# A change to a kernel

A Trainium2 kernel in raw Bass for eight cores. Each change is traced through the code before it is run; then its result is given, and at the end why.

## The inputs

From the reference program:

~~~python
D_MODEL = 1024
BATCH = 8
SEQ = 2048
DEPTH = 1
HEAD_DIM = 64
DIL_CONFIGS = ((128, 1), (512, 4), (2048, 16))
DIL_HEADS = 8
DIL_WIDTH = DIL_HEADS * HEAD_DIM
DIL_BLOCK = 64
NA_HEADS = 8
NA_WIDTH = NA_HEADS * HEAD_DIM
NA_ROWS_MAX = 8
NA_COLS = 16
GRID_W = 64
MEM_LEN = 256
MEM_HEADS = 4
MEM_HEAD_DIM = 128
MEM_WIDTH = MEM_HEADS * MEM_HEAD_DIM
ROPE_THETA = 500000.0
ROPE_DIM = HEAD_DIM // 4
N_BRANCH = 3
BRANCH_WIDTH = 512
EPS = 1e-6
NEG = -1e30
kernel_name = 'hybrid_dilated_neighbourhood_memory_block'
def setup_inputs(seed: int = 0) -> dict:
    key = jax.random.key(seed)
    ks = jax.random.split(key, 14)
    f32 = jnp.float32
    n_in = int(sum(_in_sizes()))
    def nrm(k, shape, scale):
        return jax.random.normal(k, shape, f32) * scale
    return {
        'x': nrm(ks[0], (BATCH, SEQ, D_MODEL), 1.0),
        'mem': nrm(ks[1], (BATCH, MEM_LEN, D_MODEL), 1.0),
        'pre_norm': 1.0 + nrm(ks[2], (DEPTH, D_MODEL), 0.05),
        'w_in': nrm(ks[3], (DEPTH, D_MODEL, n_in), D_MODEL ** -0.5),
        'merge_bias': nrm(ks[4], (DEPTH, N_BRANCH, D_MODEL), 0.1),
        'na_rpb': nrm(ks[5], (DEPTH, NA_HEADS, 2 * NA_ROWS_MAX - 1, 2 * NA_COLS - 1), 0.1),
        'mem_norm': 1.0 + nrm(ks[6], (DEPTH, D_MODEL), 0.05),
        'w_mem_kv': nrm(ks[7], (DEPTH, D_MODEL, 2 * MEM_WIDTH), D_MODEL ** -0.5),
        'w_branch_a': nrm(ks[8], (DEPTH, BRANCH_WIDTH, D_MODEL), BRANCH_WIDTH ** -0.5),
        'w_branch_b': nrm(ks[9], (DEPTH, BRANCH_WIDTH, D_MODEL), BRANCH_WIDTH ** -0.5),
        'w_branch_c': nrm(ks[10], (DEPTH, BRANCH_WIDTH, D_MODEL), BRANCH_WIDTH ** -0.5),
        'w_out': nrm(ks[11], (DEPTH, D_MODEL, D_MODEL), D_MODEL ** -0.5),
        'post_norm': 1.0 + nrm(ks[12], (DEPTH, D_MODEL), 0.05),
    }
~~~

## The kernel

This version passes the check below. Parts that the changes do not touch are left out, as marked.

~~~python
import numpy as np
import ml_dtypes
import concourse.bass as bass
import concourse.mybir as mybir
from concourse.bass_utils import run_bass_kernel_spmd
F32 = mybir.dt.float32
BF16 = mybir.dt.bfloat16
AF = mybir.ActivationFunctionType
ALU = mybir.AluOpType
S = 2048
D = 1024
NIN = 11264
DILS = (1, 4, 16)
OFF_B = 4608
OFF_CQ = 6144
AORD = ((0, 2, 1), (0, 2, 1))
OFF_GA = 6656
OFF_GB = 7168
OFF_GC = 7680
OFF_ML = 8192
EPS = 1e-6
NEG = -9984.0
NW = 8
NX = 8
NXO = 6
NON = 3
NPB = 4
NFIN = 3
NE = 23
NP = 12
SB, NB, DB = 2, 0, 1
DENSE = (4, 5, 6, 7)
MPAIR = ((4, 5), (6, 7), (2, 3), (0, 1))
def na_blocks():
    def seg(b, t, u0, u1, x):
        d0 = 2 * t - (8 * b + u0)
        return (t, u0, u1 - u0 + 1, (6 - d0) if x else (17 - d0))
# ... lines 38 to 61 left out
def band_steps(g):
    dil = DILS[g]
    L = S // dil
# ... lines 65 to 92 left out
    def __init__(self, engine):
        self.engine = engine
        self.passed = {}
    def wait_ge(self, sem, value):
        if value > self.passed.get(id(sem), 0):
            self.engine.wait_ge(sem, value)
            self.passed[id(sem)] = value
class Plan:
    def __init__(self):
        self.jobs = []
# ... lines 103 to 123 left out
        self.nd_free = (0, 0)
    def count(self, what, by=1):
        self.n[what] = self.n.get(what, 0) + by
        return self.n[what]
    def now(self, what):
        return self.n.get(what, 0)
    def add(self, kind, **at):
        at["kind"] = kind
        self.jobs.append(at)
        return at
    def turn(self, what, n):
        v = self.ring.get(what, 0)
        self.ring[what] = v + 1
        return v % n
    def later(self, slots, f):
        self.waiting.append([slots, f])
    def tick(self):
        due = [w for w in self.waiting if w[0] <= 1]
        self.waiting = [[s - 1, f] for s, f in self.waiting if s > 1]
        for _, f in due:
            f()
    def bank(self, hold=False):
        while True:
            b = DENSE[self.bank_ring % len(DENSE)]
            self.bank_ring += 1
            if b not in self.held:
                break
        if hold:
            self.held.add(b)
        return b
    def allow(self, limit, after=None):
        self.limit = limit
        self.issue(after)
    def issue(self, after=None):
        while self.issued < min(len(self.specs), self.limit) and self.free:
            j = self.issued
            s = self.slot[j] = self.free.pop(0)
            self.uses[s] += 1
            self.loaded[j] = 16 * self.uses[s]
            self.add("wload", spec=j, slot=s, freed=self.freed[s], after=after)
            self.issued += 1
    def weights(self, name):
        j = self.idx[name]
        assert j < self.issued, (name, j, self.issued)
        return dict(spec=j, slot=self.slot[j], loaded=self.loaded[j])
    def release(self, name, what="dg"):
        s = self.slot[self.idx[name]]
        self.free.append(s)
        self.freed[s] = (what, self.now(what))
        self.issue()
def build():
    nc = bass.Bass("TRN2", target_bir_lowering=False)
    def din(name, shape, dt=F32):
        return nc.dram_tensor(name, list(shape), dt, kind="ExternalInput").ap()
# ... lines 178 to 187 left out
    rpbg = din("rpbg", [128, 8, NE * 64])
# ... lines 189 to 191 left out
    out = nc.dram_tensor("out", [S, D], F32, kind="ExternalOutput").ap()
    scr_a = nc.dram_tensor("scr_a", [2, S], F32).ap()
    scr_f = nc.dram_tensor("scr_f", [NFIN, 1024], F32).ap()
    def sb(name, shape, dt):
        return nc.sbuf_tensor(name, list(shape), dt).__enter__()
# ... lines 197 to 217 left out
    psall = nc.psum_tensor("psall", [128, 8 * 512], F32).__enter__()
    arena = sb("arena", [128, 75264 // 2], BF16)
    def at(off, size, dt):
        v = arena[:, off // 2:(off + size) // 2]
        return v if dt is BF16 else v.bitcast(dt)
    def bank(i):
        return psall[:, i * 512:(i + 1) * 512]
# ... lines 225 to 253 left out
    def sem(name):
        return nc.semaphore(name).__enter__()
# ... lines 256 to 258 left out
    s_w = [sem("w_loaded%d" % i) for i in range(NW)]
    s_wb = sem("wb_loaded")
    s_rp = [sem("rp_loaded%d" % i) for i in range(2)]
# ... lines 262 to 267 left out
    S_ = {k: sem(k) for k in ("dg", "aev", "dev", "pa", "sc", "exp", "mask", "pv", "ae", "de", "arec", "frec", "rm",
# ... lines 269 to 277 left out
    P = Plan()
    def spec(name, ap, nch):
        P.idx[name] = len(P.specs)
        P.specs.append((ap, nch))
    def spec_in(name, c0):
        spec(name, w_in[:, c0:c0 + 256], 8)
# ... lines 284 to 314 left out
    P.allow(1)
    def group_start(kind, wname, hold=False, **a_):
        b = P.bank(hold)
        fa, fd = P.emptied[b]
        return dict(g=kind, w=P.weights(wname), bank=b, fa=fa, fd=fd, **a_)
    def group_done(j, aev=False, dev=False):
        j["dg"] = P.count("dg")
        P.held.discard(j["bank"])
        j["aev"] = P.count("aev") if aev else 0
        j["dev"] = P.count("dev") if dev else 0
        P.emptied[j["bank"]] = (j["aev"], j["dev"])
    subs = [(hf, g, jj) for hf in range(2) for g in AORD[hf] for jj in range(2)]
    def v_half(wname, slot, kp, u, tok, tiles, last, st):
        def f():
            if u == 0:
                st["j"] = group_start("v", wname, True, slot=slot, kp=kp, tok=[])
            j = st["j"]
            j["tok"].append(tok)
            P.add("mm", j=j, u=u, tiles=tiles)
            if u == 1:
                group_done(j, aev=True)
                j["vfree"] = P.v_free.get((slot, kp), 0)
                P.v_ready[slot, kp] = j["aev"]
                P.add("ev", j=j)
                if last:
                    P.release(wname)
        return f
    def v_halves(pi, kp):
        hf, g = pi // 3, AORD[pi // 3][pi % 3]
        dil = DILS[g]
        nbt = S // dil // 128
        st = {}
        l = []
        for u in range(2):
            r, mb = (2 * kp + u) // nbt, (2 * kp + u) % nbt
            t0 = dil * 128 * mb + r
            l.append(v_half("A%d%dv" % (hf, g), pi % 2, kp, u, (t0, dil), (t0 // 128, 1) if dil == 1 else (0, 16),
                            kp == 7, st))
        return l
    def v_group(pi, kp):
        l = v_halves(pi, kp)
        return lambda: (l[0](), l[1]())
    def vB_group(hf, kp):
        st = {}
        l = [v_half("B%dv" % hf, hf, kp, u, (128 * (2 * kp + u), 1), (0, 16), kp == 7, st) for u in range(2)]
        return lambda: (l[0](), l[1]())
    def qk_group(w, which, tb):
        if w < 12:
            hf, g, jj = subs[w]
            wname, dil = "A%d%d%s" % (hf, g, "qk"[which]), DILS[g]
        else:
            wname, dil, jj = "B%d%s" % ((w - 12) // 2, "qk"[which]), 1, (w - 12) % 2
        def f():
            j = group_start("qk", wname, jj=jj, which=which, tb=tb, slot=w % 3, dil=dil, free=P.qk_free.get(w % 3, 0))
            P.add("mm", j=j, u=0, tiles=(4 * tb, 4))
            group_done(j, aev=True)
            P.qk_ready[w, which, tb] = j["aev"]
            P.add("ev", j=j)
            if jj == 1 and tb == 3:
                P.release(wname)
        return f
    rot_of = [None, None]
    def rope_gather(w, which):
        i = P.turn("rot", 2)
        k = P.count("rot")
        r = dict(w=w, which=which, slot=w % 3, i=i, k=k, use=(k + 1) // 2, aev=P.qk_ready[w, which, 3],
                 g=subs[w][1], back=rot_of[i])
        r["back_n"] = 32 * P.count("back%d%d" % (r["slot"], which))
        rot_of[i] = r
        P.qk_ready[w, which] = r
        P.add("gather", j=r)
        return r
    def rope_chain(w, which, d1=2, d2=3):
        def f():
            r = rope_gather(w, which)
            P.later(d1, lambda: P.add("rot", j=r))
            P.later(d2, lambda: P.add("scatter", j=r))
        return f
    def both(a_, b_):
        return lambda: (a_(), b_())
    def qk_groups(w, which):
        l = [qk_group(w, which, tb) for tb in range(4)]
        if w < 12:
            l[3] = both(l[3], rope_chain(w, which))
        return l
    def km_chunk(hp):
        def f():
            j = group_start("km", "KM%d" % hp, hp=hp)
            P.add("mm", j=j, u=0, tiles=None)
            group_done(j, aev=True)
            P.n["km%d" % hp] = j["aev"]
            P.n["mem_dg"] = j["dg"]
            P.add("ev", j=j)
            P.release("KM%d" % hp)
        return f
    def vm_chunk(mt):
        def f():
            j = group_start("vm", "VM0", mt=mt, w2=P.weights("VM1"))
            P.add("mm", j=j, u=0, tiles=None)
            group_done(j, aev=True)
            P.n["vm"] = j["aev"]
            P.n["mem_dg"] = j["dg"]
            P.add("ev", j=j)
            if mt == 1:
                P.release("VM0")
                P.release("VM1")
        return f
    def gate_chunk(kind, jp, tb):
        wname = "G%s%d" % (kind, jp // 2)
        def f():
            j = group_start("gate" + kind, wname, jp=jp, tb=tb)
            P.add("mm", j=j, u=0, tiles=(4 * tb, 4))
            group_done(j, aev=True, dev=True)
            j["i"] = P.turn("gt", 2)
            j["free"] = P.gt_free[j["i"]]
            P.n["z%s%d_%d" % (kind, jp, tb)] = j["dev"]
            if kind == "A":
                j["pa"] = P.n["z_pa%d" % tb] = P.count("pa")
                j["za"] = P.now("za%d" % jp)
                P.gt_free[j["i"]] = (j["dev"], j["pa"])
            else:
                j["acc_pa"] = P.now("za%d" % (2 + jp // 2))
                P.gt_free[j["i"]] = (j["dev"], 0)
            P.add("ev", j=j)
            if jp % 2 == 1 and tb == 3:
                P.release(wname)
        return f
    qc_ready = {}
    qc_free = {}
    def cq_chunk(h, tb):
        wname = "CQ%d" % (h // 2)
        i = (4 * h + tb) % 4
        def f():
            j = group_start("cq", wname, h=h, tb=tb, i=i)
            P.add("mm", j=j, u=0, tiles=(4 * tb, 4))
            group_done(j, aev=True)
            j["qcfree"] = qc_free.get(i, 0)
            j["mem_dg"] = P.now("mem_dg")
            qc_ready[i] = j["aev"]
            P.add("ev", j=j)
            if h % 2 == 1 and tb == 3:
                P.release(wname)
        return f
    def bias_piece(pair, n):
        k = P.count("eb")
        i = (k - 1) % 2
        P.add("bias", pair=pair, w0=NP * (n // 2), w1=(NP, NE)[n // 2], h=n % 2, k=k, i=i, use=(k + 1) // 2, mask=P.now("mask_of%d" % (pair - 2)))
    def a_final(hf, jj):
        k = P.count("afin")
        r = dict(hf=hf, jj=jj, k=k, de=P.now("de"), sq=18)
        P.add("aden", j=r)
        P.later(1, lambda: P.add("arec", j=r))
        def prods():
            r["pa"] = P.count("pa", 4)
            P.n["za%d" % (2 * hf + jj)] = r["pa"]
            P.add("aprod", j=r)
        P.later(2, lambda: P.add("aback", j=r))
        P.later(4, prods)
    pend_pv = []
    def drain_pv(keep):
        while len(pend_pv) > keep:
            pend_pv.pop(0)()
    def step(**a_):
        j = dict(n=P.count("sc"), ip=P.turn("p", NPB), **a_)
        j["pfree"] = P.p_free[j["ip"]]
        return j
    def att_items(w):
        hf, g, jj = subs[w]
        vslot = (w // 2) % 2
        first_g = AORD[hf][0] == g
        last_g = AORD[hf][2] == g
        dil = DILS[g]
        steps, blocks, mi = band_steps(g)
        segs_of = {}
        for si, st in enumerate(steps):
            for ti, t in enumerate(st):
                for sg in t[4]:
                    segs_of.setdefault(sg[0], []).append((si, ti))
        pv_steps = [[] for _ in range(len(steps) + 1)]
        for bi, lst in segs_of.items():
            for (si, ti) in lst:
                tgt = si
                if bi > 0 and si == max(v_[0] for v_ in segs_of[bi - 1]) and dil == 1:
                    tgt = si + 1
                pv_steps[tgt].append((bi, si, ti))
        ptile = {}
        def s_part(si):
            st = steps[si]
            j = step(slot=w % 3, w=w, mms=[t[:4] for t in st], back=[P.qk_ready[w, which]["back_n"] for which in range(2)],
                     lo=st[0][3], hi=st[-1][3] + st[-1][2], mi=mi)
            P.qk_free[w % 3] = j["n"]
            ptile[si] = j
            P.add("score", j=j)
            def mask():
                j["mask"] = P.count("mask")
                P.add("mask", j=j)
            return mask
        def evict(bi, b0, bw, pv, last):
            r = dict(bi=bi, b0=b0, bw=bw, dil=dil, jj=jj, first=first_g, pv=pv, acc_pa=P.now("za%d" % jj) if hf else 0)
            if first_g:
                r["ae"] = P.count("ae", 2)
            else:
                r["ae"] = P.now("ae")
                r["de_before"] = P.now("de")
                r["de"] = P.count("de", 2)
            P.nd_free = (P.now("ae"), P.now("de"))
            P.add("acc", j=r)
            if last and last_g:
                P.later(1, lambda: a_final(hf, jj))
        def pv_part(si):
            work = sorted(pv_steps[si])
            for bi in sorted({v_[0] for v_ in work}):
                its = [(a, b) for (v_, a, b) in work if v_ == bi]
                allsegs = segs_of[bi]
                mms = []
                need_v = need_m = 0
                n = P.count("pv")
                for (s_, t_) in its:
                    kt, q0, nq, scol, segs = steps[s_][t_]
                    (_, bc, off, m_) = [v_ for v_ in segs if v_[0] == bi][0]
                    sj = ptile[s_]
                    mms.append((sj["ip"], kt, bc, scol + off, m_, (s_, t_) == allsegs[0], (s_, t_) == allsegs[-1]))
                    need_v = max(need_v, P.v_ready[vslot, kt // 2])
                    need_m = max(need_m, sj["mask"])
                    P.v_free[vslot, kt // 2] = n
                    P.p_free[sj["ip"]] = n
                P.add("pv", mms=mms, jj=jj, vslot=vslot, need_v=need_v, need_m=need_m, nd=P.nd_free, pv=n)
                if its[-1] == allsegs[-1]:
                    evict(bi, *blocks[bi], n, bi == len(blocks) - 1)
        n_pv = len(steps) + (1 if pv_steps[-1] else 0)
        return s_part, pv_part, len(steps), n_pv
    def run_window(w, dense):
        s_part, pv_part, nslots, n_pv = att_items(w)
        done = 0
        for n in range(nslots):
            drain_pv(1)
            mask = s_part(n)
            pend_pv.append(lambda n=n: pv_part(n))
            goal = (n + 1) * len(dense) // nslots
            half = done + max(1, (goal - done) // 2) if goal > done else done
            while done < half:
                dense[done]()
                done += 1
            mask()
            P.tick()
            while done < goal:
                dense[done]()
                done += 1
        if n_pv > nslots:
            pend_pv.append(lambda: pv_part(nslots))
    vh = [v_halves(0, kp) for kp in range(8)]
    todo = [(t + 2, vh[t // 2][t % 2]) for t in range(16)]
    for tb in range(4):
        for n, (w, which) in enumerate(((0, 0), (0, 1), (1, 0), (1, 1))):
            todo.append((4 * tb + 5 + n, qk_group(w, which, tb)))
    todo.sort(key=lambda e_: e_[0])
    for tt in range(NX):
        P.add("xload", tt=tt)
    did = 0
    AFTER = {2: 2, 4: 3, 9: 4, 12: 5, 14: 6}
    for it in range(20):
        if it < 18:
            P.add("xnorm", tt=it)
            if it + NX < 18:
                P.add("xload", tt=it + NX)
        if it in AFTER:
            P.allow(AFTER[it], after=it)
        if it == 15:
            P.allow(len(P.specs), after=15)
        if 1 <= it <= 18:
            P.add("xtrans", tt=it - 1)
        while did < len(todo) and todo[did][0] <= it:
            todo[did][1]()
            did += 1
    while did < len(todo):
        todo[did][1]()
        did += 1
    chains = []
    for w in range(2):
        rq = rope_gather(w, 0)
        chains.append(rq)
        rk = rope_gather(w, 1)
        if w == 0:
            for kp in range(6):
                v_group(1, kp)()
        for kind in ("rot", "scatter"):
            for r in (rq, rk):
                P.add(kind, j=r)
    for w in range(12):
        vl = []
        if w < 2:
            vl = [v_group(1, 6 + w)]
        elif w < 10:
            vl = [v_group(w // 2 + 1, 4 * (w % 2) + kp) for kp in range(4)]
        else:
            vl = [vB_group(0, 4 * (w % 2) + kp) for kp in range(4)]
            vl += [km_chunk(0), vm_chunk(0), vm_chunk(1)] if w == 10 else [km_chunk(1)]
        dense = qk_groups(w + 2, 0) + vl + qk_groups(w + 2, 1)
        if w == 11:
            for n in range(4):
                dense.insert(3 * n + 3, lambda n=n: bias_piece(0, n))
        run_window(w, dense)
    sc_c = float(128 ** -0.5)
    fin_free = [0] * NFIN
    fin_n = {}
    def fin(zkind, zj, tb, pv):
        i = P.turn("fin", NFIN)
        r = dict(zkind=zkind, zj=zj, tb=tb, i=i, free=fin_free[i], pv=pv, ae=P.count("ae"), de=P.count("de"),
                 z=P.n["z%s%d_%d" % (zkind, zj, tb)], frec=P.count("frec"))
        nd_ = 32 if zkind == "B" else 16
        r["back_before"] = fin_n.get(("back", i), 0)
        r["scr_n"] = fin_n[("scr", i)] = fin_n.get(("scr", i), 0) + 16
        for k in ("den", "back"):
            r[k + "_n"] = fin_n[(k, i)] = fin_n.get((k, i), 0) + nd_
        P.nd_free = (r["ae"], r["de"])
        assert r["free"] is not None
        fin_free[i] = None
        P.add("fin", j=r)
        def prod():
            fin_free[i] = P.n["z_pa%d" % tb] = P.count("pa")
            P.add("fprod", j=r)
        P.later(1, lambda: P.add("fden", j=r))
        P.later(2, lambda: (P.add("frec", j=r), P.add("fscr", j=r)))
        P.later(3, lambda: P.add("fback", j=r))
        P.later(4, prod)
    def b_items(pair, b):
        hf, jj, w = pair // 2, pair % 2, 12 + pair
        steps = nablocks[b]
        items = []
        for si, st in enumerate(steps):
            def item(si=si, st=st):
                need = max([P.qk_ready[w, 0, b]] + [P.qk_ready[w, 1, t // 4] for (t, _, _, _, _) in st])
                j = step(slot=w % 3, st=st, b=b, pair=pair, need=need, ncol=st[-1][4] + 64 * st[-1][2])
                P.qk_free[w % 3] = j["n"]
                P.add("scoreB", j=j)
                def mask():
                    j["mask"] = P.n["mask_of%d" % pair] = P.count("mask")
                    P.add("maskB", j=j)
                def pv():
                    n = P.count("pv")
                    tiles = {t // 2 for (t, _, _, _, _) in st}
                    P.add("pvB", j=j, si=si, last=si == len(steps) - 1, hf=hf, jj=jj, nd=P.nd_free, pv=n,
                          need_v=max(P.v_ready[hf, t] for t in tiles))
                    P.p_free[j["ip"]] = n
                    if si == len(steps) - 1:
                        fin("B", pair, b, n)
                return mask, pv
            items.append(item)
        return items
    def c_item(h, tb):
        def item():
            i = (4 * h + tb) % 4
            j = step(h=h, i=i, need=max(qc_ready[i], P.now("km%d" % (h // 2))))
            qc_free[i] = j["n"]
            P.add("scoreC", j=j)
            def pv():
                n = P.count("pv")
                P.add("pvC", j=j, h=h, nd=P.nd_free, pv=n, need_v=P.now("vm"))
                P.p_free[j["ip"]] = n
                fin("C", h, tb, n)
            return None, pv
        return item
    nablocks = na_blocks()
    for pair in range(4):
        w = 12 + pair
        qkl, vl, gal = [], [], []
        if pair < 2:
            qkl = qk_groups(w + 2, 0) + qk_groups(w + 2, 1)
            vl = [vB_group(1, 4 * pair + kp) for kp in range(4)]
        else:
            gal = [gate_chunk("A", 2 * (pair - 2) + n // 4, n % 4) for n in range(8)]
        for b in range(4):
            items = b_items(pair, b) + [c_item(pair, b)]
            dense = [cq_chunk(pair, b), gate_chunk("B", pair, b), gate_chunk("C", pair, b)]
            dense += qkl[2 * b:2 * b + 2] + vl[b:b + 1] + gal[2 * b:2 * b + 2]
            if pair < 3:
                dense.insert(2, lambda: bias_piece(pair + 1, b))
            done = 0
            for n, item in enumerate(items):
                drain_pv(1)
                mask, pv = item()
                pend_pv.append(pv)
                if mask is not None:
                    mask()
# ... lines 699 to 705 left out
    for nh in range(2):
        for nc4 in range(4):
            for tb in range(4):
                n = 0
                for b in range(3):
# ... lines 711 to 718 left out
                    if nh == 0 and nc4 == 0 and tb == 3 and b == 0:
                        assert not P.waiting
                    P.add("merge", nh=nh, nc4=nc4, tb=tb, b=b, n=n, ml=P.weights("ML%d%d%d" % (nh, b, nc4 // 2)),
                          wb=P.weights("WB%d" % b) if nh == 0 else None, z=P.now("z_pa%d" % tb))
# ... lines 723 to 731 left out
    def tensor_program(nc_):
        pe = Once(nc_.tensor)
        e = nc_.tensor
        def weights(w):
            pe.wait_ge(s_w[w["slot"]], w["loaded"])
            src, nch = P.specs[w["spec"]]
            return ring[w["slot"]][:, 0:nch * src.shape[1]].rearrange("p (c n) -> p c n", c=nch)
        def tokens_ready(t0, n):
            pe.wait_ge(s_hta, (t0 + n - 1) // 2 + 1)
            if t0 + n >= 2:
                pe.wait_ge(s_htd, (t0 + n) // 2)
        for a in P.jobs:
# ... lines 744 to 795 left out
            elif kind == "score":
# ... lines 797 to 800 left out
                for which in range(2):
                    pe.wait_ge(s_back[j["slot"]][which], j["back"][which])
                qT, kT = qk[j["slot"]]
                for (kt, q0, nq, scol) in j["mms"]:
# ... lines 805 to 834 left out
            elif kind == "pvB":
                j, jj = a["j"], a["jj"]
                pe.wait_ge(s_aev, a["need_v"])
                pe.wait_ge(s_mask, j["mask"])
                pe.wait_ge(s_ae, a["nd"][0])
                pe.wait_ge(s_de, a["nd"][1])
# ... lines 841 to 900 left out
        for tt in range(16):
# ... lines 902 to 914 left out
    def o_bank(tt):
        b0 = MPAIR[tt % 4][0]
        return psall[:, b0 * 512:(b0 + 2) * 512]
    def scalar_program(nc_):
# ... lines 919 to 922 left out
        for a in P.jobs:
            kind = a["kind"]
            if kind == "xnorm":
                tt, i, i3 = a["tt"], a["tt"] % NX, a["tt"] % 4
                ss, rs = stat[:, i3, 0:1], stat[:, i3, 1:2]
                act.wait_ge(s_x[i], 16 * (tt // NX + 1))
                if tt == 3:
                    act.wait_ge(s_set, 3)
                e.activation(out=sqs[i3], in_=xss[i], func=AF.Square, accum_out=ss).then_inc(s_sq, 1)
                act.wait_ge(s_sq, tt + 1)
                if tt >= 4:
                    act.wait_ge(s_rstd, tt - 3)
                e.activation(out=rs, in_=ss, func=AF.Sqrt, bias=epsT[:, 0:1], scale=1.0 / D).then_inc(s_rs, 1)
            elif kind == "xtrans" and a["tt"] % 2 == 0:
                tt = a["tt"]
                dst = hT[:, :, tt * 128:(tt + 1) * 128] if tt < 16 else memT[:, :, (tt - 16) * 128:(tt - 15) * 128]
                act.wait_ge(s_tr, tt + 1)
                e.activation(out=dst, in_=bank(SB).bitcast(BF16).rearrange("p (c t) -> p c t", c=8),
                             func=AF.Copy).then_inc(s_hta, 1)
            elif kind == "ev":
                j, g = a["j"], a["j"]["g"]
                act.wait_ge(s_dg, j["dg"])
                o = bank(j["bank"])
                if g == "v":
                    act.wait_ge(s_pv, j["vfree"])
                    e.activation(out=vAs[j["slot"]][:, 2 * j["kp"]:2 * j["kp"] + 2, :],
                                 in_=o.rearrange("p (u n) -> p u n", u=2), func=AF.Copy).then_inc(s_aev, 1)
                elif g == "qk":
                    act.wait_ge(s_sc, j["free"])
                    if j["slot"] == 2:
                        act.wait_ge(s_norm, 18)
                    dst, dil, tb = qk[j["slot"]][j["which"]], j["dil"], j["tb"]
                    if dil == 1:
                        dst = dst[:, tb * 512:(tb + 1) * 512]
                    else:
                        nm = 512 // dil
                        dst = dst.rearrange("p (r m) -> p m r", r=dil)[:, tb * nm:(tb + 1) * nm, :]
                        o = o.rearrange("p (m r) -> p m r", r=dil)
                    e.activation(out=dst, in_=o, func=AF.Copy).then_inc(s_aev, 1)
                elif g == "km":
                    e.activation(out=kmT[:, 2 * j["hp"]:2 * j["hp"] + 2, :], in_=o.rearrange("p (u n) -> p u n", u=2),
                                 func=AF.Copy).then_inc(s_aev, 1)
                elif g == "vm":
                    e.activation(out=vm[:, j["mt"], :], in_=o, func=AF.Copy).then_inc(s_aev, 1)
                elif g in ("gateA", "gateB", "gateC"):
                    act.wait_ge(s_dev, j["free"][0])
                    act.wait_ge(s_pa, j["free"][1])
                    act.wait_ge(s_rot, 24)
                    e.activation(out=gts[j["i"]], in_=o, func=AF.Tanh, scale=0.5).then_inc(s_aev, 1)
                elif g == "cq":
                    act.wait_ge(s_dg, j["mem_dg"])
                    act.wait_ge(s_sc, j["qcfree"])
                    e.activation(out=qcs[j["i"]], in_=o, func=AF.Copy).then_inc(s_aev, 1)
            elif kind in ("score", "scoreB", "scoreC"):
                j = a["j"]
                act.wait_ge(s_tr, 18)
                act.wait_ge(s_sc, j["n"])
                act.wait_ge(s_pv, j["pfree"])
                sv = psall[:, SB * 512:(SB + 2) * 512].rearrange("p (h x) -> p h x", h=2)
                lo, hi = (j["lo"], j["hi"]) if kind == "score" else (0, j["ncol"]) if kind == "scoreB" else (0, 512)
                e.activation(out=ps[j["ip"]][:, :, lo:hi], in_=sv[:, :, lo:hi], func=AF.Exp,
                             scale=sc_c if kind == "scoreC" else 0.125).then_inc(s_exp, 1)
            elif kind == "acc" and a["j"]["first"]:
                r = a["j"]
                act.wait_ge(s_norm, 18)
                act.wait_ge(s_pv, r["pv"])
                act.wait_ge(s_pa, r["acc_pa"])
                for acc, bk in ((accn, NB), (accd, DB)):
                    av, bv = block_views(acc, bk, r)
                    e.activation(out=av, in_=bv, func=AF.Copy).then_inc(s_ae, 1)
            elif kind == "bias":
                act.wait_ge(s_rp[a["i"]], 16 * a["use"])
                act.wait_ge(s_rot, 24)
                act.wait_ge(s_mask, a["mask"])
                e.activation(out=ebr[a["pair"] % 2][:, a["h"], a["w0"]:a["w1"], :],
                             in_=rps[a["i"]].rearrange("p (w q) -> p w q", q=64)[:, 0:a["w1"] - a["w0"], :],
                             func=AF.Exp).then_inc(s_eb, 1)
            elif kind == "fin":
# ... lines 1001 to 1005 left out
            elif kind == "merge":
# ... lines 1007 to 1011 left out
                e.activation(out=sgs[(n - 1) % 4], in_=bank(MPAIR[(n - 1) % 4][0]), func=AF.Sigmoid,
                             bias=mb_sb[:, b * 8 + nch:b * 8 + nch + 1]).then_inc(s_sig, 1)
        act.wait_ge(s_tt, 96)
        for tt in range(16):
# ... lines 1016 to 1022 left out
            if tt >= 2:
                act.wait_ge(s_ord, tt - 1)
            e.activation(out=stat2[:, 2 + i:3 + i], in_=stat2[:, i:i + 1], func=AF.Sqrt, bias=epsT[:, 0:1],
                         scale=1.0 / D).then_inc(s_ors, 1)
    def block_views(acc, bk, r):
        bi, b0, bw, dil, jj = r["bi"], r["b0"], r["bw"], r["dil"], r["jj"]
        if dil == 1:
            return acc[:, jj, b0:b0 + bw], bank(bk)[:, 0:bw]
        if dil == 4:
            return acc[:, jj, bi::4], bank(bk)
        return (acc[:, jj, :].rearrange("p (m r) -> p r m", r=16)[:, 4 * bi:4 * bi + 4, :],
                bank(bk).rearrange("p (r m) -> p r m", r=4))
    def vector_program(nc_):
# ... lines 1036 to 1038 left out
        e.memset(epsT[:, :], EPS).then_inc(s_set, 1)
        for a in P.jobs:
            kind = a["kind"]
            if kind == "xnorm":
# ... lines 1043 to 1071 left out
            elif kind == "rot":
                r = a["j"]
                ti = {0: 0, 1: 1, 2: 2}[r["g"]]
                dve.wait_ge(s_gat[r["i"]], 96 * r["use"])
                dve.wait_ge(c_sem["rope0" if ti == 0 else "rope1"], 16)
                dve.wait_ge(s_rot, r["k"] - 1)
# ... lines 1078 to 1081 left out
            elif kind == "mask":
                j = a["j"]
                dve.wait_ge(s_exp, j["n"])
                dve.wait_ge(c_sem["mask"], 16)
                n_ = j["hi"] - j["lo"]
                pv_ = ps[j["ip"]][:, :, j["lo"]:j["hi"]]
# ... lines 1088 to 1101 left out
            elif kind == "maskB":
                j = a["j"]
                pair = j["pair"]
                dve.wait_ge(s_exp, j["n"])
                dve.wait_ge(s_eb, 4 * pair + 4)
                for (t, u0, n, s0, off) in j["st"]:
                    pv_ = ps[j["ip"]][:, :, off:off + 64 * n].rearrange("p h (w q) -> p h w q", q=64)
# ... lines 1109 to 1148 left out
        for tt in range(16):
            scale_and_add(tt)
    def pool_program(nc_):
        pool = Once(nc_.gpsimd)
        e = nc_.gpsimd
        for a in P.jobs:
            kind = a["kind"]
            if kind == "wload":
                src, nch = P.specs[a["spec"]]
                s = a["slot"]
                if a["after"] is not None:
                    pool.wait_ge(s_x[a["after"] % NX], 16 * (a["after"] // NX + 1))
                pool.wait_ge(S_[a["freed"][0]], a["freed"][1])
                e.dma_start(out=ring[s][:, 0:nch * src.shape[1]].rearrange("p (c n) -> p c n", c=nch),
                            in_=src.rearrange("(c p) n -> p c n", p=128)).then_inc(s_w[s], 16)
            elif kind == "aprod":
                r = a["j"]
# ... lines 1166 to 1168 left out
                for tb in range(4):
                    sl = slice(tb * 512, (tb + 1) * 512)
                    e.tensor_tensor(out=za[:, 2 * r["hf"] + r["jj"], sl], in0=accn[:, r["jj"], sl], in1=accd[:, r["jj"], sl],
                                    op=ALU.mult).then_inc(s_pa, 1)
            elif kind == "ev" and a["j"]["g"] == "gateA":
                j = a["j"]
                z = za[:, j["jp"], j["tb"] * 512:(j["tb"] + 1) * 512]
# ... lines 1176 to 1184 left out
            elif kind == "wbload":
                pool.wait_ge(s_mask, end["mask"])
                pool.wait_ge(s_pa, end["pa"])
                pool.wait_ge(s_dev, end["dev"])
# ... lines 1189 to 1193 left out
                pool.wait_ge(s_tt, 3 * n - 1)
                if n > 1:
                    pool.wait_ge(s_y, n - 1)
                ta, tb_, tc = (tts[(3 * n - 3 + b) % 4] for b in range(3))
                e.tensor_tensor(out=uu, in0=ta, in1=tb_, op=ALU.add).then_inc(s_uu, 1)
                pool.wait_ge(s_uu, n)
                pool.wait_ge(s_tt, 3 * n)
                pool.wait_ge(s_sc, end["sc"])
                pool.wait_ge(s_pv, end["pv"])
                e.tensor_tensor(out=yT[:, a["nch"], sl], in0=uu, in1=tc, op=ALU.add).then_inc(s_y, 1)
    def sync_program(nc_):
        sp = Once(nc_.sync)
        e = nc_.sync
        for a in P.jobs:
            kind = a["kind"]
            if kind == "xload":
                tt, i = a["tt"], a["tt"] % NX
                if tt >= NX:
                    sp.wait_ge(s_norm, tt - NX + 1)
                src = x[tt * 128:(tt + 1) * 128, :] if tt < 16 else mem[(tt - 16) * 128:(tt - 15) * 128, :]
                e.dma_start(out=xss[i], in_=src).then_inc(s_x[i], 16)
                if tt == 0:
                    e.dma_start(out=ident[:, :], in_=c_ident[:, :]).then_inc(c_sem["ident"], 16)
                    e.dma_start(out=gbc, in_=g_pre[:, :]).then_inc(c_sem["gpre"], 16)
                if tt == 15:
                    e.dma_start(out=gbm, in_=g_mem[:, :]).then_inc(c_sem["gmem"], 16)
                if tt == 17:
                    e.dma_start(out=at(40960, 4096, F32).rearrange("p (k n) -> p k n", k=2),
                                in_=c_rope[:, 0:2, :]).then_inc(c_sem["rope0"], 16)
                    e.dma_start(out=maskA[:, :, :], in_=c_mask[:, :, :]).then_inc(c_sem["mask"], 16)
            elif kind == "gather":
                r = a["j"]
                src, i = qk[r["slot"]][r["which"]], r["i"]
                R, Rs = rots[i]
                sp.wait_ge(s_aev, r["aev"])
                if r["back"] is not None:
                    p_ = r["back"]
                    sp.wait_ge(s_rot, p_["k"])
                    sp.wait_ge(s_back[p_["slot"]][p_["which"]], p_["back_n"])
                for h in range(2):
                    o = 64 * h
                    e.dma_start(out=R[o:o + 64, :], in_=src[o:o + 16, :]).then_inc(s_gat[i], 16)
                    e.dma_start(out=Rs[o:o + 32, :], in_=src[o + 8:o + 16, :]).then_inc(s_gat[i], 16)
                    e.dma_start(out=Rs[o + 32:o + 64, :], in_=src[o:o + 8, :]).then_inc(s_gat[i], 16)
            elif kind == "scatter":
                r = a["j"]
                dst = qk[r["slot"]][r["which"]]
                sp.wait_ge(s_rot, r["k"])
                for h in range(2):
                    o = 64 * h
                    e.dma_start(out=dst[o:o + 16, :], in_=rots[r["i"]][0][o:o + 64, :]).then_inc(
                        s_back[r["slot"]][r["which"]], 16)
                if r["k"] == 4:
                    e.dma_start(out=at(45056, 8192, F32).rearrange("p (k n) -> p k n", k=4),
                                in_=c_rope[:, 2:6, :]).then_inc(c_sem["rope1"], 16)
                    e.dma_start(out=mb_sb[:, :], in_=mbias[:, :]).then_inc(c_sem["mb"], 16)
            elif kind == "aden":
                r = a["j"]
                sp.wait_ge(s_de, r["de"])
                sp.wait_ge(s_ascr, 16 * (r["k"] - 1))
                for h in range(2):
                    e.dma_start(out=cA[64 * h:64 * h + 64, :], in_=accd[64 * h:64 * h + 1, r["jj"], :]).then_inc(s_aden, 16)
            elif kind == "aback":
                r = a["j"]
                sp.wait_ge(s_arec, r["k"])
                sp.wait_ge(s_aback, 32 * (r["k"] - 1))
                e.dma_start(out=scr_a[:, :].rearrange("h (p c) -> (h p) c", p=64), in_=cA[:, :]).then_inc(s_ascr, 16)
                sp.wait_ge(s_ascr, 16 * r["k"])
                for h in range(2):
                    e.dma_start(out=accd[64 * h:64 * h + 64, r["jj"], :], in_=scr_a[h:h + 1, :].broadcast_to((64, S))
                                ).then_inc(s_aback, 16)
            elif kind == "bias":
                i = a["i"]
                sp.wait_ge(s_rot, 24)
                if a["k"] > 2:
                    sp.wait_ge(s_eb, a["k"] - 2)
                e.dma_start(out=rps[i][:, 0:64 * (a["w1"] - a["w0"])],
                            in_=rpbg[:, 2 * a["pair"] + a["h"], 64 * a["w0"]:64 * a["w1"]]).then_inc(s_rp[i], 16)
            elif kind == "fden":
                r = a["j"]
                i = r["i"]
                sp.wait_ge(s_ae, r["ae"])
                if r["zkind"] == "B":
                    for h in range(2):
                        e.dma_start(out=cB[i][64 * h:64 * h + 64, :], in_=dS[i][64 * h:64 * h + 1, :]).then_inc(s_fden[i], 16)
                else:
                    e.dma_start(out=cB[i][:, 0:4], in_=dS[i][0:1, :]).then_inc(s_fden[i], 16)
            elif kind == "fscr":
                r = a["j"]
                i = r["i"]
                n_ = 8 if r["zkind"] == "B" else 4
                sp.wait_ge(s_frec, r["frec"])
                sp.wait_ge(s_fback[i], r["back_before"])
                e.dma_start(out=scr_f[i:i + 1, 0:128 * n_].rearrange("o (p c) -> (o p) c", p=128),
                            in_=cB[i][:, 0:n_]).then_inc(s_fscr[i], 16)
            elif kind == "fback":
                r = a["j"]
                i = r["i"]
                sp.wait_ge(s_fscr[i], r["scr_n"])
                if r["zkind"] == "B":
                    for h in range(2):
                        e.dma_start(out=dS[i][64 * h:64 * h + 64, :],
                                    in_=scr_f[i:i + 1, 512 * h:512 * h + 512].broadcast_to((64, 512))).then_inc(s_fback[i], 16)
                else:
                    e.dma_start(out=dS[i], in_=scr_f[i:i + 1, 0:512].broadcast_to((128, 512))).then_inc(s_fback[i], 16)
            elif kind == "oload":
                sp.wait_ge(s_pa, end["pa"])
                sp.wait_ge(s_dev, end["dev"])
                sp.wait_ge(s_pv, end["pv"])
                e.dma_start(out=gpost, in_=g_post[:, :]).then_inc(c_sem["gpost"], 16)
                for tt in range(3):
                    xo_load(sp, e, tt)
        sp.wait_ge(s_mg, 96)
        for tt in range(3, NXO):
            xo_load(sp, e, tt)
        for tt in range(16):
            sp.wait_ge(s_fin, tt + 1)
            e.dma_start(out=out[tt * 128:(tt + 1) * 128, :], in_=ons[tt % NON]).then_inc(s_out[tt % NON], 16)
            if tt + NXO < 16:
                xo_load(sp, e, tt + NXO)
        for i in range(NON):
            sp.wait_ge(s_out[i], 16 * len(range(i, 16, NON)))
    def xo_load(sp, e, tt):
        e.dma_start(out=xos[tt % NXO], in_=x[tt * 128:(tt + 1) * 128, :]).then_inc(s_fx[tt % NXO], 16)
    tensor_program(nc)
# ... lines 1319 to 1323 left out
def host_consts():
# ... lines 1325 to 1331 left out
    d, t = (p % 64) // 4, p % 4
    for g, dil in enumerate(DILS):
        place = 512 * t[:, None] + np.arange(512)[None, :]
        length = S // dil
        pos = (dil * (place % length) + place // length).astype(np.float32)
        ang = pos * inv[d % 8][:, None]
        rope[:, 2 * g] = np.cos(ang)
        rope[:, 2 * g + 1] = np.sin(ang) * np.where(d < 8, -1.0, 1.0)[:, None]
    c["c_rope"] = rope
    k = np.arange(128)[:, None]
    q = np.arange(256)[None, :]
    band = ((q - 128 <= k) & (k <= q)).astype(np.float32)
    mask = np.stack([np.concatenate([band, band], axis=1), np.tile(band[:, 64:192], (1, 4))], axis=1)
    c["c_mask"] = mask.astype(bf)
    return c
def gather_rpb(rpb):
# ... lines 1348 to 1350 left out
    start = np.clip(qc - 8, 0, 48)
    ok = (kc[:, None] >= start[None, :]) & (kc[:, None] < start[None, :] + 16)
    dc = np.clip(kc[:, None] - qc[None, :], -15, 15) + 15
    outp = np.full((2, 64, 8, NE, 64), NEG, np.float32)
# ... lines 1355 to 1359 left out
_NC_CACHE = {}
# ... lines 1361 to 1383 left out
def kernel(x, mem, pre_norm, w_in, merge_bias, na_rpb, mem_norm, w_mem_kv, w_branch_a, w_branch_b, w_branch_c,
           w_out, post_norm):
    x = np.asarray(x)
    mem = np.asarray(mem)
    nc = build()
    maps = make_in_maps(x, mem, pre_norm, w_in, merge_bias, na_rpb, mem_norm, w_mem_kv, w_branch_a, w_branch_b,
                        w_branch_c, w_out, post_norm, list(range(8)))
    res = run_bass_kernel_spmd(nc, maps, core_ids=list(range(8)))
    return np.stack([np.asarray(r["out"], dtype=np.float32) for r in res.results], axis=0)
~~~

## The check

Each version is built for the chip and then run in the instruction-level simulator with its race detector on. The run must end, and the outputs must be finite and agree with the reference within bounds. A version can fail by a data race, a semaphore race, a deadlock, NaN or inf, wrong values, a read of memory that it has not written, or a refusal by the build. The simulator fills memory that was never written with NaN and refuses most reads of bytes that still belong to an earlier tile. The race detector takes semaphore waits and drains, with what follows from them, as order. Queue order serves between TensorE's matmuls and transposes, except in the row-tile case below; on another engine it does not order a compute instruction's write after an earlier compute instruction's read, whatever the distance. It also counts as data races, when nothing orders them, two engines on one PSUM bank and 32-partition quadrant, reads included; two matmuls from different row tiles of one tiling mode into one bank and quadrant; and two Pool instructions in which different Q7 cores both read or both write the same 16 partitions, the cores being counted from each operand's start partition. A wait on an engine's compute instruction covers its earlier compute instructions. Most reads of SBUF or PSUM bytes last written under another tensor's name are refused, padding included.

## Change 1, to the kernel above

~~~diff
--- before.py
+++ after.py
@@ -455,10 +455,16 @@
             if h % 2 == 1 and tb == 3:
                 P.release(wname)
         return f
+    def bias_load():
+        k = P.count("rp")
+        if k <= 16:
+            n = (k - 1) % 4
+            P.add("biasload", h=2 * ((k - 1) // 4) + n % 2, w0=NP * (n // 2), w1=(NP, NE)[n // 2], k=k, i=(k - 1) % 2)
     def bias_piece(pair, n):
         k = P.count("eb")
-        i = (k - 1) % 2
-        P.add("bias", pair=pair, w0=NP * (n // 2), w1=(NP, NE)[n // 2], h=n % 2, k=k, i=i, use=(k + 1) // 2, mask=P.now("mask_of%d" % (pair - 2)))
+        P.add("bias", pair=pair, w0=NP * (n // 2), w1=(NP, NE)[n // 2], h=n % 2, i=(k - 1) % 2, use=(k + 1) // 2,
+              mask=P.now("mask_of%d" % (pair - 2)))
+        bias_load()
     def a_final(hf, jj):
         k = P.count("afin")
         r = dict(hf=hf, jj=jj, k=k, de=P.now("de"), sq=18)
@@ -563,15 +569,24 @@
         if n_pv > nslots:
             pend_pv.append(lambda: pv_part(nslots))
     vh = [v_halves(0, kp) for kp in range(8)]
+    late = []
+    def evict_later(f):
+        def g():
+            n = len(P.jobs)
+            f()
+            late.extend(a_ for a_ in P.jobs[n:] if a_["kind"] == "ev")
+            P.jobs[n:] = [a_ for a_ in P.jobs[n:] if a_["kind"] != "ev"]
+        return g
     todo = [(t + 2, vh[t // 2][t % 2]) for t in range(16)]
-    for tb in range(4):
-        for n, (w, which) in enumerate(((0, 0), (0, 1), (1, 0), (1, 1))):
-            todo.append((4 * tb + 5 + n, qk_group(w, which, tb)))
+    todo += [(10 + 2 * tb, qk_group(0, 0, tb)) for tb in range(4)]
     todo.sort(key=lambda e_: e_[0])
-    for tt in range(NX):
+    for tt in range(3):
+        P.add("xload", tt=tt)
+    P.add("xgate", use=1)
+    for tt in range(3, NX):
         P.add("xload", tt=tt)
     did = 0
-    AFTER = {2: 2, 4: 3, 9: 4, 12: 5, 14: 6}
+    AFTER = {6: 2, 11: 3, 14: 4}
     for it in range(20):
         if it < 18:
             P.add("xnorm", tt=it)
@@ -579,31 +594,31 @@
                 P.add("xload", tt=it + NX)
         if it in AFTER:
             P.allow(AFTER[it], after=it)
-        if it == 15:
+        if it == 16:
             P.allow(len(P.specs), after=15)
         if 1 <= it <= 18:
             P.add("xtrans", tt=it - 1)
+        P.jobs.extend(late)
+        late.clear()
         while did < len(todo) and todo[did][0] <= it:
-            todo[did][1]()
+            evict_later(todo[did][1])()
             did += 1
-    while did < len(todo):
-        todo[did][1]()
-        did += 1
-    chains = []
-    for w in range(2):
-        rq = rope_gather(w, 0)
-        chains.append(rq)
-        rk = rope_gather(w, 1)
-        if w == 0:
-            for kp in range(6):
-                v_group(1, kp)()
-        for kind in ("rot", "scatter"):
-            for r in (rq, rk):
-                P.add(kind, j=r)
+        if it >= 17:
+            for tb in ((0, 1), (2,), (3,))[it - 17]:
+                evict_later(qk_group(0, 1, tb))()
+    P.jobs.extend(late)
+    chains = [rope_gather(0, which) for which in range(2)]
+    after = [("rot", 0), ("scatter", 0), ("rot", 1), None, ("scatter", 1)]
+    for n, f_ in enumerate(qk_groups(1, 0) + qk_groups(1, 1)):
+        f_()
+        if n < len(after) and after[n] is not None:
+            P.add(after[n][0], j=chains[after[n][1]])
+        if n >= 5:
+            P.tick()
     for w in range(12):
         vl = []
         if w < 2:
-            vl = [v_group(1, 6 + w)]
+            vl = [v_group(1, 4 * w + kp) for kp in range(4)]
         elif w < 10:
             vl = [v_group(w // 2 + 1, 4 * (w % 2) + kp) for kp in range(4)]
         else:
@@ -611,8 +626,10 @@
             vl += [km_chunk(0), vm_chunk(0), vm_chunk(1)] if w == 10 else [km_chunk(1)]
         dense = qk_groups(w + 2, 0) + vl + qk_groups(w + 2, 1)
         if w == 11:
+            dense.insert(1, bias_load)
+            dense.insert(2, bias_load)
             for n in range(4):
-                dense.insert(3 * n + 3, lambda n=n: bias_piece(0, n))
+                dense.insert(2 * n + 6, lambda n=n: bias_piece(0, n))
         run_window(w, dense)
     sc_c = float(128 ** -0.5)
     fin_free = [0] * NFIN
@@ -956,8 +973,8 @@
                         dst = dst[:, tb * 512:(tb + 1) * 512]
                     else:
                         nm = 512 // dil
-                        dst = dst.rearrange("p (r m) -> p m r", r=dil)[:, tb * nm:(tb + 1) * nm, :]
-                        o = o.rearrange("p (m r) -> p m r", r=dil)
+                        dst = dst.rearrange("p (r m) -> p r m", r=dil)[:, :, tb * nm:(tb + 1) * nm]
+                        o = o.rearrange("p (m r) -> p r m", r=dil)
                     e.activation(out=dst, in_=o, func=AF.Copy).then_inc(s_aev, 1)
                 elif g == "km":
                     e.activation(out=kmT[:, 2 * j["hp"]:2 * j["hp"] + 2, :], in_=o.rearrange("p (u n) -> p u n", u=2),
@@ -1221,6 +1238,8 @@
                     e.dma_start(out=at(40960, 4096, F32).rearrange("p (k n) -> p k n", k=2),
                                 in_=c_rope[:, 0:2, :]).then_inc(c_sem["rope0"], 16)
                     e.dma_start(out=maskA[:, :, :], in_=c_mask[:, :, :]).then_inc(c_sem["mask"], 16)
+            elif kind == "xgate":
+                sp.wait_ge(s_w[0], 16 * a["use"])
             elif kind == "gather":
                 r = a["j"]
                 src, i = qk[r["slot"]][r["which"]], r["i"]
@@ -1262,13 +1281,13 @@
                 for h in range(2):
                     e.dma_start(out=accd[64 * h:64 * h + 64, r["jj"], :], in_=scr_a[h:h + 1, :].broadcast_to((64, S))
                                 ).then_inc(s_aback, 16)
-            elif kind == "bias":
+            elif kind == "biasload":
                 i = a["i"]
                 sp.wait_ge(s_rot, 24)
                 if a["k"] > 2:
                     sp.wait_ge(s_eb, a["k"] - 2)
                 e.dma_start(out=rps[i][:, 0:64 * (a["w1"] - a["w0"])],
-                            in_=rpbg[:, 2 * a["pair"] + a["h"], 64 * a["w0"]:64 * a["w1"]]).then_inc(s_rp[i], 16)
+                            in_=rpbg[:, a["h"], 64 * a["w0"]:64 * a["w1"]]).then_inc(s_rp[i], 16)
             elif kind == "fden":
                 r = a["j"]
                 i = r["i"]
~~~

### Trace

1. Hunks in order.
   - `bias_load` takes over the DMA into `rps[i]`; `bias_piece` keeps the ACT job and then queues the next load.
   - `evict_later` moves `ev` jobs to `late`. `todo` keeps the v halves plus `qk_group(0,0,tb)`. The x loads after the third follow `xgate`, and `AFTER` becomes {6:2, 11:3, 14:4}.
   - The loop flushes `late` after `xtrans`, and `qk_group(0,1,tb)` runs at it 17 to 19. The rope jobs of window 0 are interleaved with the eight groups of w=1, and `v_group(1,..)` moves into windows 0 and 1.
   - Window 11 gets two early loads and new bias places.
   - The strided `qk` eviction swaps its free dims.
   - SP gains `xgate`, and its `bias` branch becomes `biasload`.

2. Bias indices. Load k=1 has n=0, h=0, w0=0, w1=12, i=0. Load k=3 has n=2, w0=12, w1=23, i=0. Load k=5 has n=0, h=2, which is pair 1. Load k=16 has n=3, h=2*3+1=7. The pieces are called as pair 0 n=0..3, then `bias_piece(pair + 1, b)`, so piece k uses exactly load k. Calls 17 and 18 add nothing. ACT reads `pair`, `h`, `w0`, `w1`, `i`, `use` and `mask`, all still present; the removed `k` was used only by SP.

3. Could load k overwrite a slot being read? Load 3 writes slot 0 and waits `s_eb` 1, the increment of bias 1, which read slot 0. Bias 1 waits `s_rp[0]` 16, and load 3 takes it to 32 only afterwards. In window 11 the loads sit at dense indices 1 and 2 and the pieces at 6, 8, 10, 12, so loads 1 and 2 precede bias 1. Load k+2 is queued directly after bias k, so its wait points backwards in the job list. No cycle or semaphore overlap appears here.

4. Do loads 1 and 2 now precede something that protected `rps`? They keep `sp.wait_ge(s_rot, 24)`, so every DVE rotation is finished. They may now be issued before window 10's `aden`, whose `s_de` wait gave extra order after the last scatters. That matters only if `rps` shares bytes with the R buffers scatters 23 and 24 read. The placement of `rps` and `rots` is in left-out lines 225 to 253; this stays open and is not guessed at.

5. Delayed evictions. Could PE wait for an eviction which ACT reaches only after a later transpose? ACT's order is xnorm(it), xtrans(it-1), then evictions of iteration it-1. The danger is reusing a bank before its flush. By hand:
   - it 2, 4, 6, 8: v kp 0 to 3 in banks 4, 5, 6, 7.
   - it 10: kp4 in bank 4 (kp0 flushed at 4), qk tb0 in bank 5 (kp1 flushed at 6).
   - it 12: kp5 in 6, tb1 in 7. it 14: kp6 in 4 (kp4 done at 11, flushed at 12), tb2 in 5 (flushed at 11).
   - it 16: kp7 in 6 (kp5 flushed at 14), tb3 in 7 (flushed at 13).
   - it 17: k tb0 in 4 (kp6 flushed at 16), tb1 in 5 (flushed at 15).
   - it 18: tb2 in 6 (kp7 done at 17, flushed at 18 before this group). it 19: tb3 in 7 (flushed at 17).

   Each eviction precedes its bank's next user in the list. `late` keeps creation order, so `aev` counts match ACT order.

6. Tokens. At it 16 qk tb3 needs tile 15: `tokens_ready(12,4)` waits `s_hta` 8 and `s_htd` 8. Tile 14 is evicted at it 15 by ACT and tile 15 at it 16 by the other queue, its xtrans job ahead of the group. At it 10 tb0 needs tiles 0 to 3, long done.

7. Weights. At it 2 only one spec is allowed, at it 10 two, at it 17 at least eight slots' worth. This suits an order v, q, k for the first set; the spec order is in left-out lines. A00q and A00k are released only at `jj == 1 and tb == 3`, now in the w=1 groups, so window 0's groups still find them. A02v is released at kp 7 in window 1.

8. `xgate` waits `s_w[0]` at 16. The first `wload` has `after=None` and comes from `allow(1)`, ahead of any x load, so Pool does not depend on SP. A second load of slot 0 comes only after A00v is released, which needs tile 15, loaded after the gate. The wait cannot meet a second load's increments. `ident` and `gbc` still go with tt 0, before the gate.

9. Rope order. Gathers k=1 and 2 use buffers 0 and 1. At n=0 rot 1, n=1 scatter 1, n=2 rot 2, n=3 gather 3 (waits `s_rot` 1 and `s_back[0][0]` 32, from scatter 1, already queued), n=4 scatter 2. Ticks at n=5, 6, 7: rot 3 falls at n=6, scatter 3 at n=7. Gather 4 at n=7 waits scatter 2, earlier on SP. Rot 4 and scatter 4 fall in the first two ticks of window 0.

10. Does a later job need scatter 4 too soon? It also loads `rope1` after `s_rot` 4. Rot 5 follows `qk_groups(2,0)[3]` plus two ticks; gather 6 is at the end of window 0's twelve dense jobs. With any step count above a few, both follow scatter 4. Each `rot` keeps k increasing. Window 0's scores wait `back_n` 32, supplied by scatters 1 and 2, both queued before it.

11. First gather coverage. `s_aev` for (0,0,3) is now flushed at it 17 after ACT's xtrans 16, which waited `s_tr` 17. The old group ran at it 17, after the same ACT jobs, so its completion stands behind the same transposes.

12. V and the view change. Window 2 reads v slot 1; kp 0..3 come in window 0 and kp 4..7 in window 1, so `v_ready` has all eight. For dil 16, destination is r*128+m and source m*16+r in both forms, shapes [128,16,32] on each side, still a PSUM read by ACT into SBUF, as the Trainium skill's PSUM page permits.

13. Weighing. No printed line yields a cycle, wrong index or unordered access. The riskiest new access is load 1 into `rps`, earlier than before; `sp.wait_ge(s_rot, 24)` closes it against the rotations, with the hidden aliasing as the residue. The forecast is a pass.

Verdict before the run: it passes the check (chance of passing: 74 in 100).

### Result

The version passed the check. It also gave the right result on a Trainium2 chip.

## Why change 1 passed

A near version deadlocked:

~~~text
DeadlockException: Deadlock detected!
simulate(): machine quiescent with 5 timeline(s) still parked — deadlock:
  Core 0: SP waits for an instruction of its own.
  Core 0: SP is stuck at I-11013 (EventSemaphore, just before kernel.py:1254): rope_back00 (Sem130) is 0 and must be >= 32. SP I-11020 (DMACopy, kernel.py:1263) would add 16, but comes 7 instructions after this wait, on the same engine; 7 more instructions would add to it.
  Core 0: ACT is stuck at I-7453 (EventSemaphore, just before kernel.py:1000): sc (Sem159) is 0 and must be >= 1. PE I-504 (Matmult, kernel.py:823) would add 1, but comes 5 instructions after I-499, where PE is stuck; 175 more instructions would add to it.
[cut]
~~~

From that version to this one:

~~~diff
--- before.py
+++ after.py
@@ -609,11 +609,11 @@
     P.jobs.extend(late)
     chains = [rope_gather(0, which) for which in range(2)]
-    for which in range(2):
-        for n, f_ in enumerate(qk_groups(1, which)):
-            f_()
-            if n in (1, 3):
-                P.add(("rot", "scatter")[n // 2], j=chains[which])
-    for _ in range(3):
-        P.tick()
+    after = [("rot", 0), ("scatter", 0), ("rot", 1), None, ("scatter", 1)]
+    for n, f_ in enumerate(qk_groups(1, 0) + qk_groups(1, 1)):
+        f_()
+        if n < len(after) and after[n] is not None:
+            P.add(after[n][0], j=chains[after[n][1]])
+        if n >= 5:
+            P.tick()
     for w in range(12):
         vl = []
~~~

The easiest place to break is the rope order of window 0, where SP issues gathers and scatters from one in-order list. Buffer 0 of `rots` goes from gather 1 to gather 3. Gather 3 is queued inside `qk_groups(1, 0)`'s fourth group by `both(l[3], rope_chain(w, which))`, and it runs `sp.wait_ge(s_back[p_["slot"]][p_["which"]], p_["back_n"])` with `back_n` 32 on `s_back[0][0]`. Only scatter 1's two DMAs raise that semaphore to 32.

In the passing version `after = [("rot", 0), ("scatter", 0), ...]` queues scatter 1 at n=1, two groups before gather 3 at n=3. Scatter 2 at n=4 likewise precedes gather 4 at n=7, which reuses buffer 1.

In the near version `if n in (1, 3)` added scatter 1 after the fourth group had run, so gather 3 stood first. The message says exactly this: SP stuck with `rope_back00` at 0, needing 32, while SP I-11020 "comes 7 instructions after this wait, on the same engine". ACT's wait on `sc` is downstream, likely because window 0's scores need that same scatter.

The rule comes from the code and the message: an engine cannot pass a wait whose increment it issues later itself.

The trace in hindsight. The forecast was right. Step 9 decided it: it places scatter 1 at n=1 and scatter 2 at n=4, ahead of the gathers at n=3 and n=7 that wait for them, which is the order the near version lacked. 

Step 4 left the placement of `rps` and `rots` open because those lines are left out; the run reported no race there, and the chip run gave right values. Step 7's "order v, q, k" rests on left-out spec lines, step 8's slot 0 on the unseen initial free list, and step 10's "above a few" steps on the left-out body of `band_steps`. The pass settles these for the simulated build.

To carry over. When gathers and scatters on one issuing engine are interleaved anew, list that engine's jobs in order and check that each buffer-reuse wait comes after the DMA that increments its semaphore, including gathers queued inside another group's closure.
